# A change to a kernel

A Trainium2 kernel in raw Bass. Each change is traced through the code before it is run; then its result is given, and at the end why.

## The inputs

From the reference program:

~~~python
D_MODEL = 1024
BATCH = 1
SEQ = 512
DEPTH = 2
GRID_W = 64
CTX_LEN = 256
EXPAND = 2
D_INNER = EXPAND * D_MODEL
HG_HEAD_DIM = 128
HG_HEADS = D_INNER // HG_HEAD_DIM
HG_STREAMS = 5
FT_GROUPS = 8
FT_GROUP_DIM = D_INNER // FT_GROUPS
CHUNK = 64
N_MIXERS = 2
N_HGRN = (DEPTH + 1) // 2
N_FOURIER = DEPTH // 2
EPS = 1e-6
DEPTH_2 = 1
N_META = 16
D_RNN = 1024
N_RNN_HEADS = 4
RNN_HEAD_DIM = D_RNN // N_RNN_HEADS
RNN_CONV_WIDTH = 4
RG_LRU_C = 8.0
D_CONV = 1024
CONV_WIDTH = 31
D_FF = 2816
FFN_RESIDUAL_WEIGHT = 0.5
IN_SIZES = (D_RNN, D_RNN, D_CONV, D_CONV, D_MODEL, D_MODEL)
IN_TOTAL = sum(IN_SIZES)
IN_SPLITS = tuple(int(v) for v in np.cumsum(IN_SIZES)[:-1])
_drawn_inputs = setup_inputs
def setup_inputs(seed=0):
    out = dict(first_inputs(seed))
    for name, value in second_inputs(seed + 1).items():
        if name != "x":
            out[name + "_2"] = value
    return out
def setup_inputs(seed=0):
    import zlib
    import numpy as np
    out = dict(_drawn_inputs(seed))
    spreads = {}
    factors = {'ctx': 7.924,
     'c_ctx': 8.0,
     'ada_b': 4.779,
     'norm_g': 3.14,
     'hg_lb_logits': 6.511,
     'hg_norm_g': 4.358,
     'ffn1_norm_2': 6.461,
     'mix_norm_2': 6.388,
     'b_in_2': 9.824,
     'rnn_conv_b_2': 12.127,
     'rg_b_a_2': 61.123,
     'rg_b_x_2': 49.451,
     'conv_dw_b_2': 64.0,
     'conv_ln_g_2': 61.368,
     'conv_ln_b_2': 200.0,
     'conv_b_proj_2': 200.0,
     'ffn2_norm_2': 21.987,
     'final_norm_2': 21.067}
    for name, (base, spread) in spreads.items():
        noise = np.random.default_rng([zlib.crc32(name.encode()), seed]).standard_normal(out[name].shape)
        drawn = base * np.exp(spread * noise) if base else spread * noise
        out[name] = __import__('jax').numpy.asarray(drawn.astype(out[name].dtype))
    for name, factor in factors.items():
        out[name] = (out[name] * factor).astype(out[name].dtype)
    return out
~~~

## The kernel

This version passes the check below. Parts that the changes do not touch are left out, as marked.

~~~python
from contextlib import ExitStack
import numpy as np
import concourse.bass as bass
from concourse import mybir
F32 = mybir.dt.float32
F32R = mybir.dt.float32r
I32 = mybir.dt.int32
ALU = mybir.AluOpType
ACT = mybir.ActivationFunctionType
ds = bass.ds
P = 128
D = 1024
KD = D // P
E = 2048
HEADS = E // P
T = 512
TT = T // P
TC = 256
CT = TC // P
TA = TC + T
AT = TA // P
GROUPS = 8
META = 16
TM = META + T
HALF = TM // 2
# ... lines 26 to 32 left out
EARLY = 4
# ... lines 34 to 37 left out
LATE = 2
# ... lines 39 to 41 left out
BF = 258
HALF_T = T // 2
FOLD = TT // 2
# ... lines 45 to 62 left out
        self.eng, self.sem, self.base, self.i, self.per, self.n = eng, sem, 0, 0, 0, 0
# ... lines 64 to 66 left out
    def wait(self, lag=0):
        self.eng.wait_ge(self.sem, self.i * self.per + self.base + self.n - lag)
    def link(self, instruction):
        self.mark(instruction)
        self.wait()
# ... lines 72 to 80 left out
        self.nc, self.at, self.start = nc, start, start
    def take(self, name, shape, dt=F32):
        size = int(np.prod(shape[1:])) * 4
        tensor = self.nc.alloc_sbuf_tensor_at(name, shape, dt, offset=self.at)
        self.at += (size + 31) // 32 * 32
        return tensor
# ... lines 87 to 99 left out
def halves(ap):
    return ap.rearrange("p (a b) -> p a b", a=2)
def program(nc, wts, ada_in, gate_in, x_in, ctx_in, meta_in, vec_in, mask_in, ident_in, dft_in, chan_in, out):
    nblocks = wts.shape[0]
    with ExitStack() as top:
        def sem(name):
            return top.enter_context(nc.semaphore(name))
# ... lines 107 to 111 left out
        ones_d = g.take("ones_d", [P, P])
        ones_h = g.take("ones_h", [P, P])
        ident = g.take("ident", [P, P])
        eps = g.take("eps", [P, 1])
# ... lines 116 to 121 stand in the diff
        gates = g.take("gates", [P, 16, 2])
        scale = g.take("scale", [P, 3, KD])
# ... lines 124 to 163 left out
        x1 = f.take("x1", [P, KD, T])
        n1 = {k: f.take(f"n1_{k}", [P, 2 if k == "tmp" else 1, T]) for k in ("sum", "sq", "tmp")}
# ... lines 166 to 179 left out
        h_now, h_fold = f.take("h_now", [P, T]), f.take("h_fold", [P, T])
# ... lines 181 to 186 left out
        hb = b.take("hb", [P, KD, TM])
        n2 = {k: b.take(f"n2_{k}", [P, 2 if k == "tmp" else 1, TM]) for k in ("sum", "sq", "tmp")}
        n_hi, n_lo = b.take("n_hi", [P, KD, TM], F32R), b.take("n_lo", [P, KD, TM], F32R)
# ... lines 190 to 206 left out
        pp, odd_taps = mk.take("pp", [P, 2, TM]), n2["tmp"][:, 1, 0:T]
        m = m.over()
        mg_hi, mg_lo = m.take("mg_hi", [P, KD, T], F32R), m.take("mg_lo", [P, KD, T], F32R)
        mt, centred_sq = m.take("mt", [P, 2, T]), m.take("centred_sq", [P, KD, T])
        m = b.over()
        fin = m.take("fin", [P, KD, T])
        ps = top.enter_context(nc.psum_tensor("ps", [P, 8, T], F32))
# ... lines 214 to 239 left out
        def residual_sems(tag):
            return {k: sem(f"{tag}_{k}") for k in ("res", "sq", "add")}
# ... lines 242 to 249 stand in the diff
        h_folded, z_out, cos_done = sem("h_folded"), sem("z_out"), sem("cos_done")
        p_hi_done, p_split = sem("p_hi_done"), sem("p_split")
# ... lines 252 to 254 left out
        for f_ in ("f1", "f2"):
            sems = {k: sem(f"{f_}_{k}") for k in ("scaled", "gate", "up", "product", "hi", "lo")}
            ffn |= {f"{f_}{c}": (sems, n_ * 8) for n_, c in enumerate("abc")}
# ... lines 258 to 260 left out
        ln_pe, ln_act, ln_dve, ln_sum = sem("ln_pe"), sem("ln_act"), sem("ln_dve"), sem("ln_sum")
        ln_norm, ln_silu, ln_hi, ln_lo = [sem(f"ln_{n}") for n in ("norm", "silu", "hi", "lo")]
# ... lines 263 to 265 left out
        nf_hi, nf_lo = y_lo[:, 0:KD], y_lo[:, KD:2 * KD]
        def col(name, j, n=1):
            return vec[:, ds(VEC[name] + j, n)]
        def row(t, j):
            return t[:, j] if isinstance(j, int) else t[:, ds(j, 1)].rearrange("p a n -> p (a n)")
        def tree(l):
            if l == 0:
                return f_st[:]
            at = TA - (TA >> (l - 1))
            return f_tree[:, :, at:at + (TA >> l)]
        def siblings(l):
# ... lines 277 to 282 stand in the diff
            def __init__(self):
# ... lines 284 to 332 left out
        def _(pool):
# ... lines 334 to 358 left out
            pool.dma_start(x1[:], x_in).then_inc(x1_in_s, 16)
            pool.wait_ge(y_cut, HEADS)
            pool.dma_start(F_raw[:], dft_in[:, 0:FOLD]).then_inc(dft_in_s, 16)
# ... lines 362 to 365 left out
        def _(pe):
# ... lines 367 to 373 left out
            def take(k):
                s, use = st.slot(k)
                pe.wait_ge(lo_ready[s], use + 2)
                return s
            def tiles(s, outs, xs, ks, start, stop, first=0):
                for n, k in enumerate(ks):
                    c = slice((first + n) * P, (first + n + 1) * P)
                    last = three(outs, w_hi[:, s, c], w_lo[:, s, c], *xs(k),
                                 start=start and n == 0, stop=stop and n == len(ks) - 1)
                return last
# ... lines 384 to 390 left out
            def mean(N, n, src, added=None, bank=6):
                if added:
                    pe.wait_ge(added["add"], KD + 1)
                else:
                    pe.wait_ge(N["sum"], 1)
                if n == TM:
                    for q in range(2):
                        last = nc.tensor.matmul(ps[:, 6 + q, 0:HALF], ones_d[:], src[:, q * HALF:(q + 1) * HALF],
                                                start=True, stop=True)
# ... lines 400 to 405 stand in the diff
            pe.sem_inc(w_used[1], 1)
# ... lines 407 to 409 left out
            for n, (raw_, a, b_) in enumerate(ADA_LOADS):
# ... lines 411 to 425 left out
            pe.wait_ge(N0C["root"], 1)
            def tile(t):
                return slice(t * P, (t + 1) * P)
            def as_cut(N, xs, earlier=0):
                def of(k):
                    pe.wait_ge(N["lo"], k + 1 + earlier)
                    return xs(k)
                return of
            def pe_head(i, j):
# ... lines 435 to 437 left out
                def begin_output():
                    k, n = next(parts)
                    xs = as_cut({"lo": y_cut}, whole(y_hi, y_lo))
# ... lines 441 to 444 left out
                    at, half = k // EARLY * KD, (KD - (LATE if k >= EARLY else 0)) // 2
# ... lines 446 to 449 left out
                def project(k, part):
# ... lines 451 to 454 left out
                    if part == "a":
                        s = take(k)
                        free(k)
                        xs = whole(h_hi, h_lo)
                        tiles(s, [ps[:, a]], as_cut(N0, xs) if j is None and k == 0 else xs, range(4), True, False)
                    elif part == "b":
                        xs = whole(h_hi, h_lo)
# ... lines 462 to 465 left out
                    elif part == "c":
                        xs = whole(hc_hi, hc_lo, 0, TC)
# ... lines 468 to 590 left out
            for i in range((KD - EARLY) // 2):
                st.enter(0, 4)
                for a in range(2):
                    for q in range(2):
                        s = take(a * 2 + q)
                        if q == 0:
                            pe.wait_ge(RC["res"], (3, 5, 7, 8)[i * 2 + a])
# ... lines 598 to 604 stand in the diff
                tiles(s, [ps[:, k]], whole(nf_hi, nf_lo), range(KD), True, True).then_inc(w_used[s], 1)
            def turn(c):
                pe.wait_ge(h_folded, c + 1)
                for t in range(TT):
                    last = nc.tensor.transpose(ps[:, 4, tile(t)], h_fold[:, tile(t)], ident[:])
                last.then_inc(pe_ft, 1)
            def over_tokens(c):
                pe.wait_ge(dft_split["dve"], 1)
                pe.wait_ge(dve_ft, c * 2 + 2)
                for t in range(TT):
                    part, m_ = divmod(t, FOLD)
                    o, at = ((ps[:, 6, 0:BF], slice(0, BF)), (ps[:, 7, 0:HALF_T], slice(HALF_T, T)))[part]
# ... lines 617 to 620 left out
            xs, second = as_cut(N1, whole(nf_hi, nf_lo)), KD // 2
# ... lines 622 to 649 left out
            def pe_group(i, j):
# ... lines 651 to 675 left out
                def begin_output(k):
# ... lines 677 to 681 left out
                    tiles(s, [ps[:, k]], whole(y_hi, y_lo), range(KD), True, False).then_inc(w_used[s], 1)
# ... lines 683 to 699 left out
            for k in range(EARLY):
                s = take(k)
                tiles(s, [ps[:, k]], last_y, range(KD, 2 * KD), False, True).then_inc(w_used[s], 1)
            st.leave(1)
            residual(RF, (KD - EARLY) // 2, 2, whole(y_hi, y_lo), T, done=EARLY)
# ... lines 705 to 712 stand in the diff
            def last_rows(R, N, done, h_, n, count):
                st.enter(0, 2)
                s = []
                for half in range(2):
                    xs = half_of(*h_, half, n)
                    for a in range(2):
# ... lines 719 to 725 stand in the diff
                st.leave(1)
            def feed_forward(tags, before_, N, last_tag, n, x_, h_, late_mean, N_next):
# ... lines 728 to 731 left out
                def first(k):
# ... lines 733 to 735 left out
                def one(S, i, before, xs):
                    st.enter(i, 2)
                    for k, reader in ((0, "scaled"), (1, "up")):
# ... lines 739 to 742 left out
                        tiles(s, o, inner if k else xs, range(KD), True, True).then_inc(w_used[s], 1)
                before_R = before_
                for tag, count in zip(tags, FF_GROUPS):
                    S, before = ffn[tag]
                    early = 0 if before else 1
                    if early:
                        one(S, 0, 0, first)
                        if halves_:
                            pe.wait_ge(RF["add"], KD + 1)
                            nc.tensor.matmul(ps[:, 4], ones_d[:], n1["sum"][:, 0], start=True, stop=True
                                             ).then_inc(NFIN["mean"], 1)
# ... lines 754 to 758 left out
                    pe.wait_ge(S["scaled"], before + count + 1)
                    if tag in half_done:
                        residual(R, KD // 2 - 1, 1, as_cut(S, hs, before + 1), n, count)
                        last_rows(R, N_next, half_done[tag], h_, n, count)
                        continue
                    residual(R, KD // 2, 1, as_cut(S, hs, before + 1), n, count)
                    pe.wait_ge(R["res"], KD + (2 if tag == tags[-1] else 1))
# ... lines 766 to 772 stand in the diff
                    s = take(k)
                    if k in WIDE:
                        p_ = WIDE.index(k)
                        pe.wait_ge(mx_acc, i * 14 + 3 + (WIDE[p_ - 2] if p_ > 1 else WIDE[p_ - 2] - 14))
                        xs = halved(n_hi, n_lo) if k < 6 else whole(n_hi, n_lo, META, TM)
                        o = bank2(2 * (p_ % 2)) if k < 6 else [ps[:, 2 * (p_ % 2)]]
                        tiles(s, o, xs if k else as_cut(NMIX, xs), range(KD), True, True).then_inc(w_used[s], 1)
# ... lines 780 to 784 left out
                    for m_ in range(2):
                        last = tiles(s, bank2(4 + 2 * m_), halved(xr_hi, xr_lo), range(2), True, True, 2 * m_)
                    last.then_inc(w_used[s], 1)
            st.leave(KD // 2)
            def from_scan(k):
# ... lines 790 to 796 stand in the diff
                        pe.wait_ge(mx_acc, KD // 2 * 14 + min(2, k + 1))
                    else:
                        pe.wait_ge(YA["res"], 2 + k - 3)
# ... lines 800 to 808 stand in the diff
            def ln_mean(bank, n, src):
                pe.wait_ge(ln_sum, n)
                nc.tensor.matmul(ps[:, bank], ones_d[:], src, start=True, stop=True).then_inc(ln_pe, 1)
            pe.wait_ge(mx_dve, (KD // 2 - 1) * 12)
# ... lines 813 to 819 stand in the diff
            s0 = take(0)
            for n in range(KD + second):
                if n < KD:
                    done = tiles(s0, [ps[:, 0]], xs, [n], n == 0, n == KD - 1, n)
# ... lines 824 to 836 left out
            for a in range(2):
                pe.wait_ge(YA["res"], 2 * KD + 1 + a)
                s = take(a)
                tiles(s, [ps[:, 2 * a]], mg, range(KD), True, True).then_inc(w_used[s], 1)
            st.leave(1)
            residual(RM, KD // 2 - 1, 1, mg, T, done=2)
# ... lines 843 to 848 stand in the diff
            own = Own(act, own_s["act"])
            run = nc.scalar.activation
            def cut(k, n=BLK):
# ... lines 852 to 854 left out
                run(w_hi[:, s, 0:n], w_raw[:, s, 0:n], ACT.Copy).then_inc(hi_ready[s], 1)
# ... lines 856 to 860 left out
            def root(N, acc, rt_, floor=eps[:]):
                act.wait_ge(N["mean"], 1)
                run(rt_, acc, ACT.Sqrt, bias=floor).then_inc(N["root"], 1)
            def norm_hi(N, hi, tmp, shift):
                for k in range(KD):
                    act.wait_ge(N["tmp"], k + 1)
                    run(hi(k), tmp(k), ACT.Identity, bias=shift(k)).then_inc(N["hi"], 1)
            def squares(R, src, sq):
                for k in range(KD):
                    if k > 1:
                        act.wait_ge(R["add"], k - 1)
                    run(sq(k), src(k), ACT.Square).then_inc(R["sq"], 1)
            def square_one(R, m_, src, sq, credit):
                act.wait_ge(R["res"], m_ + (1 + credit))
                act.wait_ge(R["add"], m_ + 2)
                run(sq, src, ACT.Square).then_inc(R["sq"], 1)
# ... lines 877 to 885 left out
            run(rgc[:, 1], rgc[:, 0], ACT.Exp, scale=-1.0).then_inc(small["act"], 1)
# ... lines 887 to 1032 left out
            def residual(R, trips, nb, src, sq, sums, ahead=True, done=0, square_first=True):
# ... lines 1034 to 1047 left out
                else:
# ... lines 1049 to 1053 left out
                    for a in range(2):
                        if sums:
                            square_one(R, one_last * 2 + a, src(one_last * 2 + a), sq, 2)
            for k in range(EARLY):
                square_one(RC, k, x1[:, k], n1["sq"][:, 0], 2)
# ... lines 1059 to 1065 stand in the diff
                run(row(z_rows, i * 2 + k), ps[:, k], ACT.Silu).then_inc(z_out, 1)
            def turned_hi(c):
                act.wait_ge(pe_ft, c * 2 + 1)
                run(t_hi[:], ps[:, 4], ACT.Copy).then_inc(act_ft, 1)
            def frequencies_hi(c):
# ... lines 1071 to 1073 left out
                run(row(g_hi, c)[:, 0:HALF_T + 1], p_cos[:], ACT.Copy).then_inc(act_ft, 1)
# ... lines 1075 to 1077 left out
            run(F_hi[:], F_raw[:], ACT.Copy).then_inc(dft_split["act"], 1)
            gate_row(0, 1)
            act.wait_ge(chan_in_s, 16)
            run(C_hi[:], C_raw[:], ACT.Copy).then_inc(dft_split["act"], 1)
# ... lines 1082 to 1097 left out
            def act_group(i, j):
                def spectrum_hi(a):
# ... lines 1100 to 1104 left out
                    run(p_hi[:, a], ps[:, a], ACT.Copy).then_inc(p_hi_done, 1)
# ... lines 1106 to 1109 left out
                def output_hi(m_):
                    if j is not None:
                        act.wait_ge(dve_ft, j * 4 + (DVE_U + 1 + 2 * m_))
                        run(row(y_hi, j * 2 + m_), yg[:], ACT.Copy).then_inc(act_ft, 1)
# ... lines 1114 to 1134 left out
            def raw_residual(R, N, blocks, src, hi, gain, sq):
                st.enter(0, sum(blocks))
                done = 0
                for m_, nb in enumerate(blocks):
# ... lines 1139 to 1142 left out
                    run(hi(m_), src(m_), ACT.Identity, bias=zero[:], scale=gain(m_)).then_inc(N["hi"], 1)
                    act.wait_ge(R["add"], m_ + 1)
                    run(sq, src(m_), ACT.Square).then_inc(R["sq"], 1)
                st.leave(1)
            act.wait_ge(meta_scaled, 1)
            run(xg_hi[:, :, 0:META], meta_g[:], ACT.Copy).then_inc(meta_hi, 1)
            raw_residual(RF, NF1, (1,) * EARLY + (2,) * (KD - EARLY), lambda m_: row(x1, m_),
                         lambda m_: row(xg_hi, m_)[:, META:TM],
                         lambda m_: fgain[:, ds(m_, 1)], n1["sq"][:, 0])
            fetch_root()
            root(NF1, ps[:, 6:8, 0:HALF], halves(rate1[:]), eps_sq[:])
# ... lines 1154 to 1160 stand in the diff
                def one(S, j, before, passed):
                    i = j + passed
# ... lines 1163 to 1168 left out
                    run(row(hi, i)[:, c0:TM], product[:, 0:n], ACT.Copy).then_inc(S["hi"], 1)
# ... lines 1170 to 1183 left out
            def half_square(R, n, a, half):
                c, m_ = n // 2, KD - 2 + a
                act.wait_ge(R["res"], 2 + m_ + 2 * half + 1)
                act.wait_ge(R["add"], KD)
# ... lines 1188 to 1196 stand in the diff
            block_norm(NMIX)
            with hinted(act, 0, KD // 2) as i:
                st.enter(i, 14)
                own.enter(i, 4)
                def out_of(k, dst, func, bias):
# ... lines 1202 to 1204 left out
                    run(halves(dst) if n == TM else dst, acc, func, bias=bias).then_inc(mx_acc, 1)
                def heads_out(dst, bias):
                    for a in range(2):
                        last = run(halves(dst[:, a]), ps[:, 4 + 2 * a:6 + 2 * a, 0:HALF], ACT.Sigmoid,
                                   bias=col(bias, i * 2 + a))
# ... lines 1210 to 1224 left out
                for a in range(2):
                    dve(2 + a)
                    run(xr_hi[:, a], xr[:, a], ACT.Copy).then_inc(mx_act, 1)
# ... lines 1228 to 1246 left out
                for a in range(2):
                    dve(7 + a)
                    run(pp[:, a], pp[:, a], ACT.Sqrt, bias=tiny[:]).then_inc(mx_act, 1)
# ... lines 1250 to 1253 left out
                for a in range(2):
                    dve(9 + a)
                    run(row(a_hi, i * 2 + a), yst[:, a], ACT.Copy).then_inc(mx_act, 1)
# ... lines 1257 to 1264 left out
            for k in range(KD):
                act.wait_ge(ln_dve, k + 1)
                run(centred_sq[:, k], cv[:, k], ACT.Square).then_inc(ln_act, 1)
                if k == KD // 2 - 1:
                    after(0)
            fetch_root()
# ... lines 1271 to 1277 stand in the diff
                if k in (1, 5):
                    after(k // 5)
                act.wait_ge(ln_norm, k + 1)
                run(cv[:, k], cv[:, k], ACT.Silu, bias=col("ln_b", k)).then_inc(ln_silu, 1)
                act.wait_ge(ln_silu, k + 1)
                run(n_hi[:, k, 0:T], cv[:, k], ACT.Copy).then_inc(ln_hi, 1)
            st.leave(1)
            with hinted(act, 0, KD // 2) as i:
                st.enter(i, 2)
                for a in range(2):
                    after(a)
                    act.wait_ge(mg_sum, i * 2 + (a + 1))
                    run(row(mg_hi, i * 2 + a), mt[:, a], ACT.Copy).then_inc(mg_hi_s, 1)
            st.leave(KD // 2)
            raw_residual(RM, NF2, (1,) * KD, lambda m_: row(hb, m_)[:, META:TM], lambda m_: row(n_hi, m_)[:, META:TM],
                         lambda m_: col("ffn2_g", m_), n2["sq"][:, 0, 0:T])
            fetch_root()
            root(NF2, ps[:, 6], rate2[:, 0:T])
            feed_forward(("f2a", "f2b", "f2c"), RD2, T, True, sg, hid, hid_hi, lambda: None)
# ... lines 1297 to 1304 stand in the diff
        def _(dve):
# ... lines 1306 to 1308 left out
            tt, ts, stt = v.tensor_tensor, v.tensor_scalar, v.scalar_tensor_tensor
# ... lines 1310 to 1316 left out
            def sum_squares(R, n, acc, sq):
                for k in range(n):
                    dve.wait_ge(R["sq"], k + 1)
                    if k:
                        dve.wait_ge(R["add"], k)
# ... lines 1322 to 1330 stand in the diff
                            dve.wait_ge(N["lo"], k - 1)
                        stt(tmp(k), src(k), gain(k), rt_, ALU.mult, ALU.mult).then_inc(N["tmp"], 1)
                    if k:
                        dve.wait_ge(N["hi"], k)
                        stt(lo(k - 1), tmp(k - 1), shift(k - 1), hi(k - 1).bitcast(F32), ALU.add, ALU.subtract
                            ).then_inc(N["lo"], 1)
# ... lines 1337 to 1343 left out
            def close_sums(R, N, acc, sq):
                dve.wait_ge(R["sq"], KD + 1)
                dve.wait_ge(R["add"], KD + 1)
                tt(acc, acc, sq, ALU.add).then_inc(N["sum"], 1)
# ... lines 1348 to 1353 left out
            for tag in ("f1a", "f2a"):
                dve.sem_inc(ffn[tag][0]["scaled"], 1)
                dve.sem_inc(ffn[tag][0]["up"], 1)
                dve.sem_inc(ffn[tag][0]["lo"], 1)
# ... lines 1358 to 1362 left out
            v.memset(zero[:], 0.0).then_inc(consts_set, 1)
# ... lines 1364 to 1366 left out
            tt(lbt[:, 1:3], lb, lbt[:, 0:1].broadcast_to([P, 2, 2 * HEADS]), ALU.subtract).then_inc(consts_set, 1)
# ... lines 1368 to 1391 left out
            dve.sem_inc(N0["sum"], 1)
            sum_squares(R0C, KD, st_sum[:, 1, 0:TC], lambda k: st_tmpc[:, k % 2])
            dve.wait_ge(R0C["add"], KD)
            dve.sem_inc(N0C["sum"], 1)
# ... lines 1396 to 1426 left out
            def dve_head(i, j, f):
# ... lines 1428 to 1443 left out
                def modulation():
# ... lines 1445 to 1450 left out
                    for n in range(KD):
                        for a, raw in enumerate((gate_raw[:], w_raw[:, s])):
                            src = raw[:, n * P:(n + 1) * P]
# ... lines 1454 to 1605 left out
            def early_row(k):
                dve.wait_ge(early_done, k + 1)
                stt(x1[:, k], ps[:, k], gates[:, k, 0:1], x1[:, k], ALU.mult, ALU.add).then_inc(RC["res"], 1)
# ... lines 1609 to 1616 left out
            def residual(R, trips, nb, out_row, factor, n, sums, N=None, ahead=True, done=0):
                if sums and not done:
                    open_sums(R, *sums)
                def one(i, cuts, last=False):
                    for a in range(2):
# ... lines 1622 to 1631 left out
                        stt(r_, acc, factor(m_), r_, ALU.mult, ALU.add).then_inc(R["res"], 1)
# ... lines 1633 to 1646 left out
            residual(RC, (KD - EARLY) // 2, 2, lambda m_: row(x1, m_), lambda m_: row(gates, m_)[:, 0:1], T,
                     sums, N1, done=EARLY)
# ... lines 1649 to 1656 stand in the diff
                c = c + later
                of_c = (lambda t: t[:, c:c + 1]) if isinstance(c, int) else (lambda t: t[:, ds(c, 1)])
                shift = ada1[:, c, 0:1] if isinstance(c, int) else row(ada1, c)[:, 0:1]
                gain = of_c(scale[:, 2])
                own.link(stt(h_now[:], row(x1, c), gain, n1["sq"][:, 0], ALU.mult, ALU.mult))
# ... lines 1662 to 1665 left out
                ts(of_c(h_mid), h_now[:, HALF_T:HALF_T + 1], shift, None, ALU.add).then_inc(h_folded, 1)
# ... lines 1667 to 1669 left out
            def cosines(c):
                mid = h_mid[:, c:c + 1] if isinstance(c, int) else h_mid[:, ds(c, 1)]
                dve.wait_ge(pe_ft, c * 2 + 2)
                stt(p_cos[:], middle[:], mid, ps[:, 6, 0:HALF_T + 1], ALU.mult, ALU.add).then_inc(cos_done, 1)
            def frequencies_lo(c):
                dve.wait_ge(act_ft, c * 2 + 2)
                hi, lo = row(g_hi, c).bitcast(F32), row(g_lo, c)
                tt(lo[:, HALF_T + 1:T], ps[:, 7, 1:HALF_T], hi[:, HALF_T + 1:T], ALU.subtract)
# ... lines 1678 to 1683 stand in the diff
            after(1)
            dve.wait_ge(dft_split["act"], 2)
# ... lines 1686 to 1757 left out
            def raw_residual(R, N, blocks, bank, src, factor, gain, hi, lo, add):
                st.enter(0, sum(blocks))
                done = 0
                for m_, nb in enumerate(blocks):
# ... lines 1762 to 1765 left out
                    stt(src(m_), ps[:, bank(m_)], factor(m_), src(m_), ALU.mult, ALU.add).then_inc(R["res"], 1)
                    after(done - 1)
                    dve.wait_ge(N["hi"], m_ + 1)
                    stt(lo(m_), src(m_), gain(m_), hi(m_).bitcast(F32), ALU.mult, ALU.subtract).then_inc(N["lo"], 1)
# ... lines 1770 to 1773 left out
            def spread(a, n):
                return vec[:, VEC[a]:VEC[a] + KD].unsqueeze(2).broadcast_to([P, KD, n])
# ... lines 1776 to 1778 left out
            tt(meta_g[:], meta[:], spread("ffn1_g", META), ALU.mult).then_inc(meta_scaled, 1)
# ... lines 1780 to 1792 left out
            def add_both(m_):
                tt(n1["sum"][:, 0], n1["sum"][:, 0], n1["sq"][:, 0], ALU.add)
                return stt(both_sum[:, META:TM], n1["sq"][:, 0], fgain_sq[:, ds(m_, 1)], both_sum[:, META:TM],
                           ALU.mult, ALU.add)
            raw_residual(RF, NF1, (1,) * EARLY + (2,) * (KD - EARLY),
                         lambda m_: m_ if m_ < EARLY else 2 * (m_ % 2), lambda m_: row(x1, m_),
                         lambda m_: row(gates, m_ + KD)[:, 0:1],
# ... lines 1800 to 1807 stand in the diff
                    i = j + passed
                    acc = [ps[:, 2 * k:2 * k + 2, 0:HALF] if n == TM else ps[:, 2 * k] for k in range(2)]
                    g_, p_, r_ = [halves(t_[:]) if n == TM else t_[:, 0:n] for t_ in (gated, product, rate_)]
# ... lines 1811 to 1816 left out
                    dve.wait_ge(S["lo"], i + (before + 1))
# ... lines 1818 to 1822 left out
                    dve.wait_ge(S["hi"], i + (before + 1))
                    tt(row(lo, i)[:, c0:TM], product[:, 0:n], row(hi, i)[:, c0:TM].bitcast(F32),
                       ALU.subtract).then_inc(S["lo"], 1)
# ... lines 1826 to 1839 left out
            def half_row(R, n, a, half, tag):
# ... lines 1841 to 1846 left out
                stt(x, ps[:, 2 * a + half, 0:c], 0.5, x, ALU.mult, ALU.add).then_inc(R["res"], 1)
            def half_sum(R, N, n, a, half):
# ... lines 1849 to 1851 left out
                acc = n2["sum"][:, 0, c]
                tt(acc, acc, (n2["sq"], n2["tmp"])[a][:, 0, c], ALU.add).then_inc(N["sum"] if a else R["add"], 1)
# ... lines 1854 to 1860 stand in the diff
            def final_norm(ks):
                def of():
                    for k in ks:
                        own.mark(stt(hb[:, k, META:TM], x1[:, k], col("final_g", k), n1["sq"][:, 0],
# ... lines 1865 to 1868 left out
            dve.wait_ge(NF1["root"], 1)
# ... lines 1870 to 1877 left out
            with hinted(dve, 0, KD // 2) as i:
# ... lines 1879 to 1886 left out
                def tap(a, t):
                    dst = (row(cv, i * 2 + a), odd_taps)[t % 2]
                    src = vpad[:, META + t:META + t + T]
# ... lines 1890 to 1918 left out
                for t in range(RW):
                    for a in range(2):
                        src = xpad[:, a, t:t + TM]
# ... lines 1922 to 1930 left out
                        else:
                            own.wait()
                            stt(xr[:, a], src, w_, xr[:, a], ALU.mult, ALU.add).then_inc(mx_dve, 1)
# ... lines 1934 to 1951 left out
                for a in range(2):
                    actv(3 + a)
                    tt(ii[:, a], ii[:, a], xr[:, a], ALU.mult)
                    stt(pp[:, a], (gvs, ggs)[a][:], 1.0, pp[:, a], ALU.add, ALU.mult).then_inc(mx_dve, 1)
# ... lines 1956 to 1971 left out
                some_taps(6)
# ... lines 1973 to 1979 stand in the diff
            total, other = centred_sq[:, KD - 1], centred_sq[:, KD - 2]
# ... lines 1981 to 1992 left out
            tt(total, total, other, ALU.add).then_inc(ln_sum, 1)
            after(2)
            gated(2, 2)
            dve.wait_ge(ln_pe, 1)
# ... lines 1997 to 2004 left out
            for k in range(2, KD):
                if k == 4:
                    after(0)
                dve.wait_ge(ln_act, k + 1)
# ... lines 2009 to 2011 left out
                own.mark(tt(dst, dst, centred_sq[:, k], ALU.add))
            own.wait()
# ... lines 2014 to 2023 stand in the diff
                    after(0)
# ... lines 2025 to 2028 left out
                if k < KD:
                    stt(cv[:, k], cv[:, k], col("ln_g", k), lroot, ALU.mult, ALU.mult).then_inc(ln_norm, 1)
# ... lines 2031 to 2050 left out
            raw_residual(RM, NF2, (1,) * KD, lambda m_: 2 * (m_ % 2), lambda m_: row(hb, m_)[:, META:TM], lambda m_: 1.0,
                         lambda m_: col("ffn2_g", m_), lambda m_: row(n_hi, m_)[:, META:TM],
                         lambda m_: row(n_lo, m_)[:, META:TM], lambda m_: tt(total, total, square, ALU.add))
            dve.wait_ge(NF2["root"], 1)
            own.link(v.reciprocal(rate2[:, 0:T], rate2[:, 0:T]))
            feed_forward(("f2a", "f2b", "f2c"), RD2, NOUT, T, True, rate2, sg, hid, hid_hi, hid_lo,
                         (lambda: None,))
# ... lines 2058 to 2064 stand in the diff
            row_(0, 0)
            add_square(RD2, KD - 2, n2["sum"][:, 0, 0:T], n2["sq"][:, 0, 0:T])
            row_(1, 0)
# ... lines 2068 to 2082 stand in the diff
def _blocks(w, ks=None):
    w = np.asarray(w)
    k, m = w.shape[0] // P, w.shape[1] // P
    tiles = w.reshape(k, P, m, P).transpose(2, 1, 0, 3)
    groups, at = [], 0
# ... lines 2088 to 2094 left out
def _stream(i):
# ... lines 2096 to 2110 left out
    def feed_forward(name):
        gu, down = _blocks(i[name + "_w_gu_2"][0])[0], _blocks(i[name + "_w_down_2"][0], FF_GROUPS)
        blocks, at = [], 0
# ... lines 2114 to 2164 left out
    return masks, np.eye(P, dtype=np.float32), np.ascontiguousarray(seq), np.ascontiguousarray(chan)
def kernel(**inputs):
# ... lines 2167 to 2170 left out
    masks, ident, seq, chan = _tables()
# ... lines 2172 to 2182 left out
~~~

## The check

Each version is built for the chip and then run in the instruction-level simulator with its race detector on. The run must end, and the outputs must be finite and agree with the reference within bounds. A version can fail by a data race, a semaphore race, a deadlock, NaN or inf, wrong values, a read of memory that it has not written, or a refusal by the build. The simulator fills memory that was never written with NaN and refuses most reads of bytes that still belong to an earlier tile. The race detector takes semaphore waits and drains, with what follows from them, as order. Queue order serves between TensorE's matmuls and transposes, except in the row-tile case below; on another engine it does not order a compute instruction's write after an earlier compute instruction's read, whatever the distance. It also counts as data races, when nothing orders them, two engines on one PSUM bank and 32-partition quadrant, reads included; two matmuls from different row tiles of one tiling mode into one bank and quadrant; and two Pool instructions in which different Q7 cores both read or both write the same 16 partitions, the cores being counted from each operand's start partition. A wait on an engine's compute instruction covers its earlier compute instructions. Most reads of SBUF or PSUM bytes last written under another tensor's name are refused, padding included.

## Change 1, to the kernel above

~~~diff
--- before.py
+++ after.py
@@ -116,6 +116,7 @@
         zero = g.take("zero", [P, 1])
         tiny = g.take("tiny", [P, 1])
         eps_sq = g.take("eps_sq", [P, 1])
+        inv = g.take("inv", [P, 8])
         unused, warm = g.take("unused", [P, 1]), g.take("warm", [P, 1])
         ada0 = g.take("ada0", [P, 16, 2])
         ada1 = g.take("ada1", [P, 16, 2])
@@ -242,8 +243,9 @@
         def norm_sems(tag, *steps):
             return {k: sem(f"{tag}_{k}") for k in steps}
         N0, N0C, N1, NMIX = [norm_sems(t, "sum", "mean", "root", "tmp", "hi", "lo") for t in ("n0", "n0c", "n1", "nmix")]
-        NFIN, NOUT = norm_sems("nfin", "mean", "root", "hi", "lo"), norm_sems("nout", "sum", "mean", "root", "lo")
-        NF1, NF2 = [norm_sems(t, "sum", "mean", "root", "hi", "lo") for t in ("nf1", "nf2")]
+        NFIN, NOUT = norm_sems("nfin", "mean", "root"), norm_sems("nout", "sum", "mean", "root", "lo")
+        NF1, NF2 = [norm_sems(t, "mean", "root", "hi", "lo") for t in ("nf1", "nf2")]
+        inverse_ready, spread_done = sem("inverse_ready"), sem("spread_done")
         R0, R0C, RC, RF, RD1, RM, RD2 = [
             residual_sems(t) for t in ("r0", "r0c", "rc", "rf", "rd1", "rm", "rd2")]
         meta_scaled, meta_hi = sem("meta_scaled"), sem("meta_hi")
@@ -277,6 +279,12 @@
             return tree(l).rearrange("p d (m h) -> p d m h", h=2)
         def rate(j):
             return rgc[:, 6:8].rearrange("p a k -> p (a k)")[:, ds(j, 1)]
+        def token_tiles(n):
+            return [*range(0, n - P + 1, P), *([n - P] if n % P else [])]
+        def over_two(bank, n):
+            return ps[:, bank:bank + 2].rearrange("p a b -> p (a b)")[:, 0:n]
+        def roots_in(bank, n):
+            return ps[:, bank, 0:2 * n:2]
         def hinted(eng, first, end):
             return nc.Fori(first, end, engines=[eng.engine], hint_back_edge=True)
         class Stream:
@@ -400,6 +408,19 @@
                 else:
                     last = nc.tensor.matmul(ps[:, bank, 0:n], ones_d[:], src[:, 0:n], start=True, stop=True)
                 last.then_inc(N["mean"], 1)
+            def token_means(bank, src, n):
+                for t, a in enumerate(token_tiles(n)):
+                    last = nc.tensor.matmul(ps[:, bank, 2 * t:2 * t + 2], src[:, a:a + P], ones_d[:, 0:2],
+                                            start=True, stop=True)
+                return last
+            def spread(count, bank, diagonals, n):
+                pe.wait_ge(inverse_ready, count)
+                m_ = min(n, T)
+                last = nc.tensor.matmul(ps[:, bank, 0:m_], ones_h[:], diagonals[:, 0:m_], start=True, stop=True)
+                if n > T:
+                    last = nc.tensor.matmul(ps[:, bank + 1, 0:n - T], ones_h[:], diagonals[:, T:n],
+                                            start=True, stop=True)
+                last.then_inc(spread_done, 1)
             def tile_cols(t):
                 return slice(t * P, (t + 1) * P)
             pe.sem_inc(w_used[0], 1)
@@ -598,7 +619,9 @@
                         tiles(s, [ps[:, 2 * a]], whole(y_hi, y_lo), range(q * KD, (q + 1) * KD), q == 0, q == 1
                               ).then_inc(w_used[s], 1)
                 st.leave(1)
-            mean(N1, T, n1["sum"][:, 0])
+            pe.wait_ge(N1["sum"], 1)
+            token_means(6, n1["sum"][:, 0], T).then_inc(N1["mean"], 1)
+            spread(1, 7, n1["tmp"][:, 1], T)
             def gates_of(i, k):
                 s = take(k)
                 pe.wait_ge(z_out, i * 2 + (k + 1))
@@ -705,8 +728,10 @@
             def mean_of_half(N, n, half):
                 c = n // 2
                 pe.wait_ge(N["sum"], half + 1)
-                nc.tensor.matmul(ps[:, 6 + half, 0:c], ones_d[:], n2["sum"][:, 0, half * c:(half + 1) * c],
-                                 start=True, stop=True).then_inc(N["mean"], 1)
+                token_means(6 + half, n2["sum"][:, 0, half * c:(half + 1) * c], c).then_inc(N["mean"], 1)
+            def spread_half(half):
+                c = HALF_T
+                spread(4 + half, 4 + half, n2["tmp"][:, 1, half * c:(half + 1) * c], c)
             def half_of(hi, lo, half, n):
                 c = slice(TM - n + half * (n // 2), TM - n + (half + 1) * (n // 2))
                 return lambda k: ([hi[:, k, c]], [lo[:, k, c]])
@@ -719,7 +744,13 @@
                         if half == 0:
                             s.append(take(a))
                             pe.wait_ge(R["res"], KD - 2 + a + 1)
-                        last = tiles(s[a], [ps[:, 2 * a + half, 0:n // 2]], xs, range(count), True, True)
+                        o, split = [ps[:, 2 * a + half, 0:n // 2]], count
+                        if half and a:
+                            split = count // 2
+                            tiles(s[a], o, xs, range(split), True, False)
+                            spread_half(0)
+                        first = split % count
+                        last = tiles(s[a], o, xs, range(first, count), not first, True, first)
                         last.then_inc(w_used[s[a]] if half else done, 1)
                         if half and a == 0:
                             mean_of_half(N, n, 0)
@@ -766,7 +797,9 @@
                     before_R = R
             feed_forward(("f1a", "f1b", "f1c"), RF, NF1, RD1, TM, (xg_hi, xg_lo), (hid1_hi, hid1_lo),
                          lambda: mean(NF1, TM, both_sum, RF), NMIX)
-            mean(NMIX, TM, n2["sum"][:, 0])
+            pe.wait_ge(NMIX["sum"], 1)
+            token_means(6, n2["sum"][:, 0], TM).then_inc(NMIX["mean"], 1)
+            spread(2, 4, n2["tmp"][:, 1], TM)
             with hinted(pe, 0, KD // 2) as i:
                 st.enter(i, 14)
                 for k in range(14):
@@ -790,7 +823,7 @@
                 late = k - (KD - 2)
                 pe.wait_ge(mx_dve, (KD // 2 - 1) * 12 if late < 0 else KD // 2 * 12 - 1 + late)
                 return whole(a_hi, a_lo)(k)
-            def rnn_out(ks, aside=None):
+            def rnn_out(ks, asides={}):
                 st.enter(0, len(ks))
                 for n, k in enumerate(ks):
                     if k < 4:
@@ -800,9 +833,9 @@
                     s = take(n)
                     o, xs = [ps[:, YA_BANK[k % 4]]], from_scan if k == 0 else whole(a_hi, a_lo)
                     first = 0
-                    if aside and n == 0:
-                        first = 2
-                        tiles(s, o, xs, range(first), True, False)
+                    for at, aside in asides.items() if n == 0 else ():
+                        tiles(s, o, xs, range(first, at), not first, False, first)
+                        first = at
                         aside()
                     tiles(s, o, xs, range(first, KD), not first, True, first).then_inc(w_used[s], 1)
                 st.leave(1)
@@ -813,7 +846,10 @@
             rnn_out((0, 1, 2, 3))
             ln_mean(6, 1, centred_sq[:, KD - 1])
             rnn_out((4, 5))
-            rnn_out((6, 7), lambda: ln_mean(7, 2, centred_sq[:, 0]))
+            def ln_variance():
+                pe.wait_ge(ln_sum, 2)
+                token_means(7, centred_sq[:, 0], T).then_inc(ln_pe, 1)
+            rnn_out((6, 7), {2: ln_variance, 5: lambda: spread(3, 6, odd_taps, T)})
             st.enter(0, 2)
             pe.wait_ge(YA["res"], 7)
             xs, second = as_cut({"lo": ln_lo}, whole(n_hi, n_lo)), KD // 2
@@ -843,6 +879,7 @@
             feed_forward(("f2a", "f2b", "f2c"), RM, NF2, RD2, T, (n_hi, n_lo), (hid_hi, hid_lo),
                          lambda: mean(NF2, T, n2["sum"][:, 0], RM), NOUT)
             mean_of_half(NOUT, T, 1)
+            spread_half(1)
         @block.scalar
         def _(act):
             st = Stream()
@@ -1059,7 +1096,9 @@
             residual(RC, (KD - EARLY) // 2, 2, lambda m_: row(x1, m_), n1["sq"][:, 0], True, done=EARLY)
             fetch_root()
             act.wait_ge(N1["sum"], 1)
-            root(N1, ps[:, 6], n1["sq"][:, 0])
+            root(N1, roots_in(6, TT), inv[:, 0:TT])
+            act.wait_ge(spread_done, 1)
+            run(n1["sq"][:, 0], ps[:, 7], ACT.Copy).then_inc(N1["root"], 1)
             norm_hi(N1, lambda k: nf_hi[:, k], lambda k: n1["tmp"][:, k % 2], lambda k: ada1[:, k, 0:1])
             def gate_row(i, k):
                 after(k)
@@ -1154,7 +1193,7 @@
             def block_norm(N):
                 fetch_root()
                 act.wait_ge(N["sum"], 1)
-                root(N, ps[:, 6:8, 0:HALF], halves(n2["sq"][:, 0]))
+                root(N, roots_in(6, TT + 1), inv[:, 0:TT + 1])
                 norm_hi(N, lambda k: n_hi[:, k], lambda k: n2["tmp"][:, k % 2], lambda k: zero[:])
             def feed_forward(tags, last_R, n, last, gated, product, hi, aside):
                 c0 = TM - n
@@ -1188,9 +1227,8 @@
                 run((n2["sq"], n2["tmp"])[a][:, 0, half * c:(half + 1) * c],
                     hb[:, m_, TM - n + half * c:TM - n + (half + 1) * c], ACT.Square).then_inc(R["sq"], 1)
             def half_root(N, n, half):
-                c = n // 2
                 act.wait_ge(N["mean"], half + 1)
-                run(n2["sq"][:, 0, half * c:(half + 1) * c], ps[:, 6 + half, 0:c], ACT.Sqrt, bias=eps[:]
+                run(inv[:, half * TT:half * TT + FOLD], roots_in(6 + half, FOLD), ACT.Sqrt, bias=eps[:]
                     ).then_inc(N["root"], 1)
             feed_forward(("f1a", "f1b", "f1c"), RD1, TM, False, sg1, hid1, hid1_hi,
                          lambda: root(NFIN, ps[:, 4], n1["sq"][:, 0]))
@@ -1271,7 +1309,7 @@
             after(1)
             st.leave(1)
             act.wait_ge(ln_pe, 2)
-            run(n2["sq"][:, 0, 0:T], ps[:, 7], ACT.Sqrt, bias=eps[:]).then_inc(ln_act, 1)
+            run(inv[:, 0:TT], roots_in(7, TT), ACT.Sqrt, bias=eps[:]).then_inc(ln_act, 1)
             run(warm[:], zero[:], ACT.Silu)
             st.enter(0, 2)
             for k in range(KD):
@@ -1297,8 +1335,8 @@
             fetch_root()
             half_square(RD2, T, 0, 0)
             half_square(RD2, T, 1, 0)
+            half_root(NOUT, T, 0)
             half_square(RD2, T, 0, 1)
-            half_root(NOUT, T, 0)
             half_square(RD2, T, 1, 1)
             half_root(NOUT, T, 1)
         @block.vector
@@ -1322,9 +1360,21 @@
                         tt(acc, acc, sq(k), ALU.add).then_inc(R["add"], 1)
                     else:
                         v.tensor_copy(acc, sq(k)).then_inc(R["add"], 1)
-            def norm_apply(N, src, gain, shift, tmp, rt_, hi, lo):
+            def inverse(count, n, diagonals, at=0):
+                m_, rest = n // P, n % P
+                tiles_ = len(token_tiles(n))
+                own.link(v.reciprocal(inv[:, at:at + tiles_], inv[:, at:at + tiles_]))
+                last = stt(diagonals[:, 0:m_ * P].rearrange("p (t s) -> p t s", s=P),
+                           ident[:].unsqueeze(1).broadcast_to([P, m_, P]), float(P),
+                           inv[:, at:at + m_].unsqueeze(2).broadcast_to([P, m_, P]), ALU.mult, ALU.mult)
+                if rest:
+                    last = ts(diagonals[:, m_ * P:n], ident[:, P - rest:P], inv[:, at + m_:at + m_ + 1], float(P),
+                              ALU.mult, ALU.mult)
+                last.then_inc(inverse_ready, 1)
+            def norm_apply(N, count, n, src, gain, shift, tmp, rt_, hi, lo):
                 dve.wait_ge(N["root"], 1)
-                own.link(v.reciprocal(rt_, rt_))
+                inverse(count, n, tmp(1))
+                dve.wait_ge(spread_done, count)
                 for k in range(KD + 1):
                     if k < KD:
                         if k > 1:
@@ -1649,8 +1699,8 @@
             own.link(stt(scale[:, 2], ada1[:, 8:16, 0:1].rearrange("p k n -> p (k n)"), 1.0,
                          vec[:, VEC["norm_g1"]:VEC["norm_g1"] + KD], ALU.add, ALU.mult))
             own.mark(ts(shift2[:], ada1[:, 0:8, 0:1].rearrange("p k n -> p (k n)"), 2.0, None, ALU.mult))
-            norm_apply(N1, lambda k: x1[:, k], lambda k: scale[:, 2, k:k + 1], lambda k: ada1[:, k, 0:1],
-                       lambda k: n1["tmp"][:, k % 2], n1["sq"][:, 0], lambda k: nf_hi[:, k], lambda k: nf_lo[:, k])
+            norm_apply(N1, 1, T, lambda k: x1[:, k], lambda k: scale[:, 2, k:k + 1], lambda k: ada1[:, k, 0:1],
+                       lambda k: n1["tmp"][:, k % 2], ps[:, 7], lambda k: nf_hi[:, k], lambda k: nf_lo[:, k])
             def fold(c, later=0):
                 if later:
                     dve.wait_ge(pe_ft, c * 2 + 1)
@@ -1678,6 +1728,7 @@
                 tt(lo[:, 0:HALF_T + 1], p_cos[:], hi[:, 0:HALF_T + 1], ALU.subtract).then_inc(dve_ft, 1)
             st.enter(0, 2)
             after(0)
+            dve.wait_ge(N1["root"], 2)
             fold(0)
             dve.wait_ge(dft_split["act"], 1)
             tt(F_lo[:], F_raw[:], F_hi[:].bitcast(F32), ALU.subtract).then_inc(dft_split["dve"], 1)
@@ -1800,8 +1851,8 @@
                          lambda m_: fgain[:, ds(m_, 1)], lambda m_: row(xg_hi, m_)[:, META:TM],
                          lambda m_: row(xg_lo, m_)[:, META:TM], add_both)
             def block_norm(N, name):
-                norm_apply(N, lambda k: hb[:, k], lambda k: col(name, k), lambda k: zero[:],
-                           lambda k: n2["tmp"][:, k % 2], n2["sq"][:, 0], lambda k: n_hi[:, k], lambda k: n_lo[:, k])
+                norm_apply(N, 2, TM, lambda k: hb[:, k], lambda k: col(name, k), lambda k: zero[:],
+                           lambda k: n2["tmp"][:, k % 2], over_two(4, TM), lambda k: n_hi[:, k], lambda k: n_lo[:, k])
             def feed_forward(tags, last_R, N, n, last, rate_, gated, product, hi, lo, meanwhile):
                 c0 = TM - n
                 def one(S, j, before, aside, passed=0):
@@ -1854,7 +1905,7 @@
             def half_inverse(N, n, half):
                 c = slice(half * (n // 2), (half + 1) * (n // 2))
                 dve.wait_ge(N["root"], half + 1)
-                own.link(v.reciprocal(n2["sq"][:, 0, c], n2["sq"][:, 0, c]))
+                inverse(4 + half, n // 2, n2["tmp"][:, 1, c], half * TT)
             def invert_final():
                 dve.wait_ge(NFIN["root"], 1)
                 own.link(v.reciprocal(n1["sq"][:, 0], n1["sq"][:, 0]))
@@ -1973,7 +2024,7 @@
                 assert not taps
             st.leave(KD // 2)
             own.leave(KD // 2)
-            lroot = n2["sq"][:, 0, 0:T]
+            lroot = ps[:, 6]
             def gated(n, k):
                 st.wait_done(dve, n)
                 tt(gate[:, 0, k], ps[:, YA_BANK[k % 4]], gate[:, 0, k], ALU.mult).then_inc(YA["res"], 1)
@@ -2014,10 +2065,11 @@
             tt(total, total, other, ALU.add).then_inc(ln_sum, 1)
             gated(0, 4)
             after(1)
+            dve.wait_ge(ln_act, KD + 1)
+            inverse(3, T, odd_taps)
             gated(1, 5)
             st.leave(1)
-            dve.wait_ge(ln_act, KD + 1)
-            own.link(v.reciprocal(lroot, lroot))
+            dve.wait_ge(spread_done, 3)
             st.enter(0, 2)
             for k in range(KD + 1):
                 if k == 2:
@@ -2058,7 +2110,7 @@
             def finished(half, ks):
                 c, x = slice(half * HALF_T, (half + 1) * HALF_T), META + half * HALF_T
                 for k in ks:
-                    stt(fin[:, k, c], hb[:, k, x:x + HALF_T], col("out_g", k), n2["sq"][:, 0, c], ALU.mult, ALU.mult
+                    stt(fin[:, k, c], hb[:, k, x:x + HALF_T], col("out_g", k), ps[:, 4 + half, 0:HALF_T], ALU.mult, ALU.mult
                         ).then_inc(NOUT["lo"], 1)
             row_ = lambda a, half: half_row(RD2, T, a, half, "f2c")
             st.enter(0, 2)
@@ -2068,15 +2120,18 @@
             half_sum(RD2, NOUT, T, 0, 0)
             half_sum(RD2, NOUT, T, 1, 0)
             row_(0, 1)
+            half_inverse(NOUT, T, 0)
             half_sum(RD2, NOUT, T, 0, 1)
-            half_inverse(NOUT, T, 0)
+            dve.wait_ge(spread_done, 4)
+            finished(0, range(0, 2))
             row_(1, 1)
-            finished(0, range(0, 2))
+            finished(0, range(2, 3))
             half_sum(RD2, NOUT, T, 1, 1)
             st.leave(1)
-            finished(0, range(2, 6))
+            finished(0, range(3, 6))
             half_inverse(NOUT, T, 1)
             finished(0, range(6, KD))
+            dve.wait_ge(spread_done, 5)
             finished(1, range(KD))
 def _cols(a):
     return np.asarray(a).reshape(-1, P).T
~~~

### Trace

1. The hunks in order.
- SBUF gains `inv` [P, 8]. `NFIN`, `NF1` and `NF2` lose unused keys; `inverse_ready` and `spread_done` are added.
- Helpers are added: `token_tiles`, `over_two`, `roots_in`.
- PE gains `token_means` (2 columns per token tile) and `spread` (`ones_h` times diagonals).
- N1: means go to bank 6 and the spread to bank 7, from `n1["tmp"][:, 1]`.
- NOUT halves: means in banks 6 and 7, spreads in banks 4 and 5. `last_rows` splits one product for `spread_half(0)`.
- NMIX: means in bank 6, spread in banks 4 and 5.
- `rnn_out` takes a dict of asides. Layer norm uses means in bank 7 and its spread in bank 6, from `odd_taps`.
- ACT: roots go into `inv`. A copy of bank 7 to `n1["sq"]` raises `N1["root"]` to 2. `half_root(0)` moves earlier.
- DVE: `inverse` is added; `norm_apply` gains a count and a PSUM `rt_`; `fold` is preceded by `N1["root"]` >= 2; the layer norm and final halves are reordered.

2. Are the arithmetic and shapes right? For n = 512 the tiles start at 0, 128, 256 and 384. Each matmul gives means in token order on partitions, in two equal columns, and `0:2*n:2` reads columns 0, 2, 4, 6. For n = 528, `range(0, 401, 128)` gives the same four plus 400. Then `rest` is 16. Columns 112:128 of `ident` against `inv[:, 4]` pick tokens 400+112 to 400+127, which are 512 to 527. A diagonal scaled by 128 and multiplied by `ones_h` is the reciprocal if `ones_h` holds 1/128. Its fill is left out; its name and the factor `float(P)` fit that.

3. Is `inv` wide enough, and written before it is read? NMIX uses 5 columns. Half 1 uses `at` = 4 with 2 tiles, columns 4 and 5 of 8. Every reciprocal comes after the matching root wait: `N["root"]`, or `ln_act` >= KD + 1. `own.link` waits for the reciprocal before the `stt` reads it.

4. Are the operands legal? The fp32 matmuls write 2, 256, 512 or 16 columns. `spread` for 528 writes 512 into bank 4 and 16 into bank 5, so neither matmul crosses a bank. The DVE `stt` in `norm_apply` has one PSUM tensor, `rt_`, with `src` in SBUF. The Trainium skill's PSUM page allows one PSUM tensor input to a VectorE instruction. This closes.

5. The N1 path. PE waits `N1["sum"]` >= 1, writes bank 6 and increments `N1["mean"]`. ACT's `root` waits for the mean, writes `inv[:, 0:4]` and sets `N1["root"]` to 1. DVE waits for 1, inverts, writes the diagonals in `tmp(1)` and sets `inverse_ready` to 1. PE spreads into bank 7 and sets `spread_done` to 1.

6. Who reads bank 7 next? ACT has `act.wait_ge(spread_done, 1)` and then `run(n1["sq"][:, 0], ps[:, 7], ACT.Copy).then_inc(N1["root"], 1)`. DVE, in `norm_apply(N1, 1, T, ..., ps[:, 7], ...)`, has `dve.wait_ge(spread_done, count)` with count 1 and then `stt(tmp(k), src(k), gain(k), rt_, ...)`. Both reads cover 128 partitions of bank 7 and start on the same value of the same semaphore.

7. Does another wait separate them? At k = 0, DVE has passed `N["root"]` >= 1, which the `inv` root already met; the copy's increment makes 2. The `k > 1` wait is skipped, so `stt(tmp(0))` reads bank 7 at once. At k = 1, `stt(tmp(1))` is issued before `dve.wait_ge(N["hi"], 1)`. Only from k = 2 does DVE stand behind `N["hi"]` >= 1, an ACT instruction after the copy. The new `dve.wait_ge(N1["root"], 2)` stands after the whole `norm_apply`, before `fold(0)`.

8. Could ACT be held instead? Its copy precedes `norm_hi`, so no `N1["tmp"]` wait stands before it. Its waits are `N1["sum"]`, `N1["mean"]` and `spread_done` >= 1, none of which follows a DVE `stt` of k = 0 or 1. No printed line orders the ACT read against the first two DVE reads. The PSUM page says ScalarE and VectorE reads of one bank and quadrant collide even as read against read, and the stated check counts such reads. This is a data race on bank 7.

9. Is `tmp(1)` overwritten while PE reads it? The k = 1 `stt` comes after `spread_done` >= 1, carried by the only spread matmul. Closed.

10. NMIX: banks 4 and 5. ACT's NFIN root reads bank 4, but spread 2 waits on `inverse_ready` 2, which follows ACT's later NMIX root. Only DVE reads the spread here, as ACT makes no copy. PE's first wide product climbs through `NMIX["lo"]` >= 8, which comes after `stt(tmp(7))`. So the heads' writes to banks 4 to 7 find the reads finished.

11. Layer norm: PE runs products 0 and 1, then `ln_variance` on `ln_sum` 2, then products 2 to 4, then spread 3. ACT's root needs `ln_pe` 2. DVE's `inverse(3, T, odd_taps)` needs `ln_act` 9 and sits before `gated(1, 5)`. Chunk 6 asks for `YA["res"]` >= 5, which `gated(2, 2)` meets, so no cycle shows there. Bank 6's previous mean was read by DVE before `ln_sum` 2.

12. Final halves: DVE reaches `half_inverse(NOUT, T, 0)` after `row_(0, 1)`. ACT's root 0 needs only mean 1, which PE issues after the half 1, a = 0 product. PE then splits the a = 1 product and waits for `inverse_ready` 4. DVE's `half_sum(0, 1)` needs one ACT square, and the wait for `spread_done` 4 precedes `row_(1, 1)`. No cycle. The diagonals occupy row 1 of `n2["tmp"]` while squares use row 0, and banks 4 and 5 lie outside the products' 0 to 3.

13. Do the counts of `spread_done` and `inverse_ready` hold? The PE order is 1, 2, 3, 4, 5, each once and outside the hardware loops; DVE issues inversions in the same order. Only DVE increments `inverse_ready` and only PE `spread_done`, so no semaphore race appears.

14. Weighing: values, shapes and progress appear sound. The fault met first is in the N1 normalisation. ACT's copy and DVE's k = 0 and k = 1 reads of PSUM bank 7 share one release and have no order between them. It is present on every schedule as a missing order, and both engines are close to that point together. The forecast is a PSUM bank race.

Verdict before the run: it fails with a data race (chance of passing: 5 in 100).

### Result

The version failed with a data race.

~~~text
PsumBankConflict: PSUM bank conflict (core 0): Activation READ(ps) and the earlier DVE READ(ps) both use PSUM bank 7, partitions 0-31, and nothing orders them: the earlier instruction is DVE instruction #1140 and engine Activation is only synchronized with DVE instructions through #1138.
Prior Instruction I-7780 : DVE TensorScalarPtr out=[dt.float32@n1_tmp_111_set+512:[[1024, 128], [1, 512]]] in=[dt.float32@x1_108_set+512:[[4096, 128], [1, 512]], dt.float32@scale_66_set+17:[[24, 128], [1, 1]], dt.float32@ps_set+3584:[[4096, 128], [1, 512]]] op0=AluOpType.mult reverse0=False op1=AluOpType.mult reverse1=False apply_transpose=False is_tensor_scalar_addr=False is_scalar_tensor_tensor=True is_tensor_tensor_scan=False negate_second_output=False  update:S[n1_tmp]++1
Current Instruction I-5500 : ACT Activation wait:S[spread_done]>=1 out=[dt.float32@n1_sq_110_set:[[512, 128], [1, 512]]] in=[dt.float32@ps_set+3584:[[4096, 128], [1, 512]], 0, 1, 0] func=ActivationFunctionType.Copy  update:S[n1_root]++1
~~~

## Trying a fix

Steps 6 to 8 found it: `ps_set+3584` is bank 7. The DVE read #1140 writes `n1_tmp` at +512 with `scale` at +17, so k = 1; ACT's copy knows DVE only through #1138. The copy needs a wait covering every DVE read; `norm_hi` supplies it.

~~~diff
--- before.py
+++ after.py
@@ -1098,7 +1098,7 @@
             act.wait_ge(N1["sum"], 1)
             root(N1, roots_in(6, TT), inv[:, 0:TT])
+            norm_hi(N1, lambda k: nf_hi[:, k], lambda k: n1["tmp"][:, k % 2], lambda k: ada1[:, k, 0:1])
             act.wait_ge(spread_done, 1)
             run(n1["sq"][:, 0], ps[:, 7], ACT.Copy).then_inc(N1["root"], 1)
-            norm_hi(N1, lambda k: nf_hi[:, k], lambda k: n1["tmp"][:, k % 2], lambda k: ada1[:, k, 0:1])
             def gate_row(i, k):
                 after(k)
~~~

The last wait in `norm_hi` is `N1["tmp"]` >= 8, which follows all eight DVE reads of bank 7, so the moved copy follows them too. `norm_apply` needs only the first `N1["root"]`, so no cycle appears; `fold(0)` still waits for 2. PE's next printed write to bank 7 follows `fold(0)`. The remaining risk is a later fault in the layer norm or final halves, where some bank assignments are left out. Chance of passing: 77 in 100.

The patched version passed the check.

The pass confirms that placing the copy after `norm_hi` cures the fault under the check; no chip was run. It keeps the change. "The copy needs a wait" is too strong: DVE waiting for `N1["root"]` 2 after `inverse` and before its first read of bank 7 would also do. PE's bank 7 order rests partly on left-out `dve_ft` increments. No other printed spread is read by both engines.

## Why change 1 failed

The deciding rule comes from the stated check and the Trainium skill's PSUM page: two engines must not touch one bank and quadrant unordered, reads included. Before the change, ACT's root wrote `n1["sq"]` in SBUF and DVE read the result there, so only ACT read the mean's bank, which was bank 6. A chip would be harmed if the reads overlap: the page reports `PSUM_COLLISION` and mostly wrong data for colliding reads. The chip was not run.

The trace in hindsight. The forecast was right, and steps 6 to 8 decided it. The run names one of the two reads that step 8 found unordered, k = 1. Recounted: the tiles 0, 128, 256, 384, 400; tokens 512 to 527; `inv` columns 4 and 5; `YA["res"]` 5 for product row 6. Step 2 rested on the left-out fill of `ones_h`, which it inferred from the name and the factor `float(P)`. The patched version keeps the lines of steps 10 to 12 as they were, so its pass settles those doubts for the check, though not for a chip.

To carry over. When a value moves from SBUF into a PSUM bank and two engines read it, look for an order between their reads, whichever semaphores release them. Two unordered reads of one bank and quadrant by different engines count as a race too.
